# A change to a kernel

A Trainium2 kernel in raw Bass. Each change is traced through the code before it is run; then its result is given, and at the end why.

## The inputs

From the reference program:

~~~python
D_MODEL = 1024
BATCH = 1
SEQ = 256
DEPTH = 2
HEAD_DIM = 64
CONV_CH = 512
CONV_K = 3
FOX_HEADS = 8
FOX_WIDTH = FOX_HEADS * HEAD_DIM
EVEN_IN = 3 * CONV_CH + 3 * FOX_WIDTH + FOX_HEADS
Q_BLOCK = 128
NSA_GROUPS = 4
NSA_HPG = 4
NSA_HEADS = NSA_GROUPS * NSA_HPG
NSA_WIDTH = NSA_HEADS * HEAD_DIM
NSA_KV = NSA_GROUPS * HEAD_DIM
CMP_LEN = 32
CMP_STRIDE = 16
SLC_LEN = 64
SLC_TOPN = 16
WINDOW = 512
SLC_QCHUNK = 16
ODD_IN = NSA_WIDTH + 6 * NSA_KV + 3 * NSA_HEADS
REL_BUCKETS = 32
REL_MAX_DIST = 128
PEER_HEADS = 8
PEER_NKEYS = 128
PEER_EXPERTS = PEER_NKEYS * PEER_NKEYS
PEER_QDIM = 128
PEER_TOPK = 16
PEER_CHUNK = 128
N_EVEN = (DEPTH + 1) // 2
N_ODD = DEPTH // 2
EPS = 1e-6
NEG_INF = -1e30
FORCE_SCORE = 1e6
N_HEADS = D_MODEL // HEAD_DIM
SWA_Q_HEADS = N_HEADS // 2
SWA_KV_HEADS = max(1, SWA_Q_HEADS // 4)
MOBA_HEADS = N_HEADS - SWA_Q_HEADS
SWA_WIDTH = SWA_Q_HEADS * HEAD_DIM
SWA_KV_WIDTH = SWA_KV_HEADS * HEAD_DIM
MOBA_WIDTH = MOBA_HEADS * HEAD_DIM
def setup_inputs(seed=0):
    out = dict(first_inputs(seed))
    for name, value in second_inputs(seed + 1).items():
        if name != "x":
            out[name + "_2"] = value
    return out
def setup_inputs(seed=0):
    import zlib
    import numpy as np
    out = dict(_drawn_inputs(seed))
    spreads = {}
    factors = {'ada_b': 3.166,
     'even_q_g': 8.0,
     'even_k_g': 8.0,
     'odd_b_gate': 48.79,
     'odd_q_g': 8.0,
     'odd_k_g': 8.0,
     'odd_cmp_pos': 4.393,
     'ada_b_2': 2.764,
     'mix_b_in_2': 5.7,
     'attn_sinks_2': 4.736,
     'group_gain_2': 8.207,
     'rel_table': 4.234}
    for name, (base, spread) in spreads.items():
        noise = np.random.default_rng([zlib.crc32(name.encode()), seed]).standard_normal(out[name].shape)
        drawn = base * np.exp(spread * noise) if base else spread * noise
        out[name] = jnp.asarray(drawn.astype(out[name].dtype))
    for name, factor in factors.items():
        out[name] = (out[name] * factor).astype(out[name].dtype)
    return out
~~~

## The kernel

This version passes the check below. Parts that the changes do not touch are left out, as marked.

~~~python
import math
from contextlib import ExitStack
import numpy as np
import concourse.bass as bass
from concourse import mybir
F32 = mybir.dt.float32
F32R = mybir.dt.float32r
U32 = mybir.dt.uint32
ALU = mybir.AluOpType
ACT = mybir.ActivationFunctionType
AX = mybir.AxisListType
P = 128
S = 256
TT = S // P
# ... lines 15 to 18 left out
EPS = 1e-6
BIG = 1e30
FMAX = 3.0e38
UNIT = 1024
SLOTS = 4
FF = 2816
NF = FF // P
NE = 128
PH = 8
TOPK = 16
NCMP = 15
CMP_LEN = 32
# ... lines 31 to 37 stand in the diff
EARLY = 6 * KD
NVEC = 30
TW = 384
_COLS = [("ident", P), ("ones", P), ("bd", P), ("iota", P), ("cmask", TW), ("rowmask", 1),
         ("adab", NVEC * KD), ("norm", 4 * KD), ("pre", 6 * KD), ("post", 6 * KD),
         ("convw", 12), ("bf", 1), ("fqg", 1), ("fkg", 1), ("nqg", 1), ("nkg", 3),
         ("pos", 2 * CMP_LEN), ("w2", 2 * P), ("keys", 2 * NE), ("bgate", 48),
         ("mixb", 2 * 13), ("gain", 2 * KD), ("sinks", 2 * 8)]
COL = {}
_at = 0
for _n, _w in _COLS:
    COL[_n] = (_at, _w)
    _at += _w
NPAR = _at
TAB = {"rel": (0, 16), "rel2": (16, 16), "hot": (32, 512), "mask": (544, 512), "mask2": (1056, 512)}
# ... lines 53 to 64 left out
def program(nc, xT, par, tab, vrow, cond, ada, stream, outT, upto=None):
# ... lines 66 to 79 left out
    split_no = {ph: i for i, ph in enumerate(p for p in PHASES if p[:3] in ("pee", "ffn"))}
# ... lines 81 to 85 left out
    with ExitStack() as ctx:
# ... lines 87 to 90 left out
        def over(name, other, shape, at=0, dt=F32R):
            return nc.alloc_sbuf_tensor_at(name, shape, dt, offset=place[other] + 4 * at)
# ... lines 93 to 97 left out
        ps = [ctx.enter_context(nc.psum_tensor(f"ps{i}", [P, 512], F32)) for i in range(8)]
# ... lines 99 to 105 left out
        small = sb("small", [P, 64])
        arena = sb("arena", [P, NE, S])
        score = sb("score", [P, TT, 16, NE])
        whi = sb("unit_high", [P, 2, UNIT], F32R)
        pick = sb("pick", [P, 7, NE])
        flat = arena[:].rearrange("p a b -> p (a b)")
# ... lines 112 to 120 left out
        ident, ones, bd, iota = pc("ident"), pc("ones"), pc("bd"), pc("iota")
        eps = small[:, 0:1]
# ... lines 123 to 129 left out
        v_sb = cut(4 * TT * 2 * P).rearrange("p (a b) -> p a b", b=P)
# ... lines 131 to 143 left out
        gates = cut(TT * 48).rearrange("p (a b) -> p a b", a=TT)
        gsum = cut(TT * 48).rearrange("p (a b) -> p a b", a=TT)
# ... lines 146 to 168 left out
        adaw = score[:].rearrange("p a g n -> p (a g n)").rearrange("p (a n) -> p a n", a=SLOTS)
# ... lines 170 to 172 left out
        hparts = over("hidden_parts", "arena", [P, 2, NF, S], sum_at)
        cut(2 * NF * S)
        assert used[0] <= ffn_at
        vsum = small[:, 40:64].rearrange("p (v k) -> p v k", k=KD)
        r_sv = pick[:, 0:2, :].rearrange("p a b -> p (a b)").rearrange("p (g k) -> p g k", g=16)
        r_si = sb("r_si", [P, 16, TOPK], U32)
        r_sif = pick[:, 2:4, :].rearrange("p a b -> p (a b)").rearrange("p (g k) -> p g k", g=16)
        r_cv = pick[:, 4, :].rearrange("p (g k) -> p g k", g=PH)
        r_ci = sb("r_ci", [P, PH, TOPK], U32)
        r_ab = sb("r_ab", [P, 2, NE], U32)
        r_abf = pick[:, 5:7, :]
        r_out = sb("r_out", [P, TT, 3, NE])
        r_outT = sb("r_outT", [P, 3, S])
        r_sum = small[:, 8:16]
        r_rec = small[:, 16:24]
# ... lines 188 to 195 stand in the diff
        xhi = over("expert_x_high", "x", [P, KD, S])
        xlo = over("expert_x_low", "hT", [P, KD, S])
        wlo = over("unit_low", "ring", [P, SLOTS, UNIT])
        xparts = over("norm_parts", "score", [P, 2, KD, S])
        ahi = over("expert_high", "pick", [P, 2, S])
        alo = over("expert_low", "r_out", [P, 2, S])
        ysb = flat[:, NE * S - TT * D:].rearrange("p (t n) -> p t n", t=TT)
        pq = stat
        passed = sem("passed")
        params_in = sem("params_in")
        loaded = [sem(f"unit_loaded{s}") for s in range(SLOTS)]
# ... lines 207 to 266 left out
        gelu_ready = sem("gelu_ready")
# ... lines 268 to 270 left out
        routeT_ready = sem("routeT_ready")
        routeT_read = sem("routeT_read")
        column_ready = sem("column_ready")
        gates_split = sem("gates_split")
        ones_ready = sem("ones_ready")
        unit_mult = sem("unit_mult")
        x_saved = sem("x_saved")
        x_back = sem("x_back")
        hot_ready = sem("hot_ready")
        hot2_ready = sem("hot2_ready")
        g_ready = sem("g_ready")
        g_read = sem("g_read")
# ... lines 283 to 296 left out
        def wait_unit(pe, unit, it=0, per=0):
# ... lines 298 to 300 left out
        def wait_used(eng, unit, it=0, per=0):
# ... lines 302 to 307 left out
        def _(sp):
            sp.dma_start(cond_early, cond[0:1, 0:D].to_broadcast([P, D])).then_inc(c_in, 16)
# ... lines 310 to 320 left out
            with sp.Fori(1, rounds) as i:
# ... lines 322 to 331 left out
        def _(pe):
            def products(out, unit, rhs, it=0, per=0, m=P, h_from=None):
                w = slot_of(unit)
                wait_unit(pe, unit, it, per)
                for kt in range(KD):
                    if h_from is not None:
                        pe.wait_ge(h_ready, h_from + kt + 1)
                    mm = pe.matmul(out, w[:, kt, 0:m], rhs(kt), start=(kt == 0), stop=(kt == KD - 1))
                mm.then_inc(unit_done, 1)
            def products_split(out, unit, n, xh, xl, it=0, per=0, x_from=None):
                hi, lo = (w.rearrange("p (k n) -> p k n", k=KD) for w in parts_of(unit, n))
                pe.wait_ge(wlo_ready, it * per + (n + 1))
                for kt in range(KD):
# ... lines 345 to 348 left out
                    mm = pe.matmul(out, lo[:, kt, :], xh[:, kt, :], start=False, stop=(kt == KD - 1))
                mm.then_inc(unit_done, 1)
            def products_t(bank, unit, n=P, it=0, per=0, brow=None):
                w = slot_of(unit)
                wait_unit(pe, unit, it, per)
                for tt in range(TT):
                    out = bank[:, tt * n:(tt + 1) * n]
                    for kt in range(KD):
                        mm = pe.matmul(out, hT[:, kt, tt * P:(tt + 1) * P], w[:, kt, 0:n],
                                       start=(kt == 0), stop=(kt == KD - 1 and brow is None))
                    if brow is not None:
                        mm = pe.matmul(out, ones[0:1, :], brow, start=False, stop=True)
                mm.then_inc(unit_done, 1)
            def sum_squares(no):
                for kt in range(KD):
                    pe.wait_ge(sq_ready, 4 * no + kt // 2 + 1)
                    mm = pe.matmul(ps[0][:, 0:S], ones, sq[:, kt, :], start=(kt == 0), stop=(kt == KD - 1))
                mm.then_inc(ss_ready, 1)
# ... lines 367 to 370 left out
            def scores(g, k, inst):
                pe.wait_ge(neg_ready, g + k + 1)
                h = slice(inst["half"] * HD, inst["half"] * HD + HD)
                bank = ps[4 + k % 2]
                if inst["kind"] == "cmp":
                    for tt in range(TT):
                        mm = pe.matmul(bank[:, tt * NCMP:(tt + 1) * NCMP], inst["q"][h, tt * P:(tt + 1) * P],
                                       inst["k"][h, :], start=True, stop=True)
                else:
                    row = inst.get("row")
                    for tt in range(TT):
                        out = bank[:, 0:P] if tt == 0 else bank[:, P:TW]
                        n = P * (tt + 1)
                        mm = pe.matmul(out, inst["q"][h, tt * P:(tt + 1) * P], inst["k"][h, 0:n],
                                       start=True, stop=row is None)
                        if row is not None:
                            mm = pe.matmul(out, ones[0:1, :], row(n), start=False, stop=True)
                mm.then_inc(s_ready, 1)
            def turn(g, k, inst):
                bank, pr = ps[6 + k % 2], prob[:, k % 2]
                pe.wait_ge(pn_ready, g + k + 1)
                if inst["kind"] == "cmp":
                    for tt in range(TT):
                        mm = pe.transpose(bank[0:NCMP, tt * P:(tt + 1) * P], pr[:, tt * NCMP:(tt + 1) * NCMP], ident)
                else:
                    for b in range(3):
                        mm = pe.transpose(bank[:, b * P:(b + 1) * P], pr[:, b * P:(b + 1) * P], ident)
                mm.then_inc(t_ready, 1)
            def attend(g, k, inst, before=()):
# ... lines 400 to 406 left out
                if inst["kind"] == "cmp":
                    mm = pe.matmul(out, inst["v"], pT[0:NCMP, 0:S], start=begins, stop=ends)
                else:
                    pe.matmul(out, inst["v"][0], pT[:, 0:S], start=begins, stop=False)
                    mm = pe.matmul(out[:, P:S], inst["v"][1], pT[:, S:TW], start=False, stop=ends)
                if inst["last"]:
                    mm.then_inc(o_done, 1)
# ... lines 414 to 421 left out
            def spread(unit, n, it, per, f, first, last):
                hi, lo = (w.rearrange("p (k n) -> p k n", k=KD) for w in parts_of(unit, n))
                pe.wait_ge(wlo_ready, it * per + (n + 1))
                for m in range(KD):
# ... lines 426 to 428 left out
                    mm = pe.matmul(out, lo[:, m, :], hparts[:, 0, f, :], start=False, stop=last, skip_group_check=True)
                mm.then_inc(unit_done, 1)
            def spread_t(unit, n, a, it, per, first, last):
                hi, lo = parts_of(unit, n)
                pe.wait_ge(wlo_ready, it * per + (n + 1))
                for tt in range(TT):
                    toks = slice(tt * P, (tt + 1) * P)
                    for c, (act_part, w) in enumerate(((ahi, hi), (ahi, lo), (alo, hi))):
                        for b in range(2):
                            mm = pe.matmul(ps[4 + 2 * tt + b][:, :], act_part[:, a % 2, toks], w[:, b * 512:(b + 1) * 512],
                                           start=first and c == 0, stop=last and c == 2)
                mm.then_inc(unit_done, 1)
# ... lines 441 to 490 left out
            def mix1(u):
# ... lines 492 to 515 left out
                for a in range(2):
                    pe.wait_ge(blk_ready, 2 * (a + 1))
                    for q in range(4):
                        w = slot_of(u + 4 * a + q)
                        wait_unit(pe, u + 4 * a + q)
                        for l in range(8):
                            mm = pe.matmul(ps[a][:, 0:2 * NCMP], w[:, l, :], blk[:, a, q * 8 + l, :, :],
                                           start=(q == 0 and l == 0), stop=(q == 3 and l == 7))
                        mm.then_inc(unit_done, 1)
# ... lines 525 to 531 left out
                for c in range(2):
                    mm = pe.matmul(ps[1][0:NCMP, c * P:(c + 1) * P], chid[:, 1, c * NCMP:(c + 1) * NCMP],
                                   pc("w2", P, P), start=True, stop=True)
                mm.then_inc(cmp_mm, 1)
# ... lines 536 to 539 left out
                with pe.Fori(0, 2) as i:
# ... lines 541 to 548 left out
                with pe.Fori(0, 4) as i:
# ... lines 550 to 572 left out
            def hyb(ph, l, u):
# ... lines 574 to 602 left out
                with pe.Fori(0, 3) as i:
# ... lines 604 to 608 left out
                for grp in range(2):
                    for kt in range(4):
                        mm = pe.matmul(ps[grp][:, 0:S], ones, sq[:, 4 * grp + kt, :], start=(kt == 0), stop=(kt == 3))
                mm.then_inc(on_ready, 1)
                pe.wait_ge(on_ready, 6 * l + 6)
                output(u)
            def ffn(ph, no, u):
                n = split0[ph]
                with pe.Fori(0, NF // 2) as i:
# ... lines 618 to 626 left out
                with pe.Fori(0, 4) as i:
# ... lines 628 to 633 left out
            def peer(ph, l, u):
# ... lines 635 to 639 left out
                for hd in range(PH):
# ... lines 641 to 645 left out
                    for tt in range(TT):
                        for half in range(2):
                            rows_ = slice(half * HD, half * HD + HD)
                            mm = pe.matmul(ps[2 + 2 * (hd % 2) + half][:, tt * P:(tt + 1) * P],
                                           pq[rows_, hd % 2, tt * P:(tt + 1) * P], keys[rows_, :],
                                           start=True, stop=True)
                    mm.then_inc(ps_ready, 1)
                u += PH
                n = split0[ph] - NPLAIN
                with pe.Fori(0, NPLAIN // 4) as i:
                    for e in range(4):
                        pe.wait_ge(gelu_ready, i * 4 + (NE * l + e + 1))
                        products(ps[e % 2][:, 0:S], u + e, h, i, 4)
                def expert(k, it=0, per=0, x_from=None):
# ... lines 660 to 670 stand in the diff
                for k in range(NPLAIN, NPLAIN + 4):
                    expert(k, 0, 0, 4 * split_no[ph] if k == NPLAIN else None)
                with pe.Fori(0, (DIRECT - NPLAIN) // 4 - 1) as i:
# ... lines 674 to 693 stand in the diff
                pe.wait_ge(alo_ready, a + 2)
                for k in range(4):
                    spread_t(u + k, n + k, a + k, 0, 0, k == 0, False)
                with pe.Fori(0, NE // 4 - 2) as i:
                    for k in range(4, 8):
                        spread_t(u + k, n + k, a + k, i, 4, False, False)
                for k in range(NE - 4, NE):
                    spread_t(u + k, n + k, a + k, 0, 0, False, k == NE - 1)
                for b in range(2):
                    pe.wait_ge(y_act, 2 * l + b + 1)
                    pe.wait_ge(y_dve, 2 * l + b + 1)
                    for k in range(4 * b, 4 * b + 4):
                        for tt in range(TT):
                            c0 = (k % 2) * S + tt * P
                            mm = pe.transpose(ps[k // 2][:, c0:c0 + P], ysb[:, tt, k * P:(k + 1) * P], ident)
                        if k % 2:
                            mm.then_inc(y_turned, 1)
            pe.wait_ge(params_in, 48)
            for ph in phases:
                sum_squares(norm_no[ph])
                if ph == "mix0":
                    pe.wait_ge(tab_ready, 1)
                    for a, name in enumerate(("rel", "rel2")):
                        c0, w = TAB[name]
                        h0 = TAB["hot"][0]
                        mm = pe.matmul(ps[2 + a][0:16, :], tabs[0:32, c0:c0 + w], tabs[0:32, h0:h0 + 512],
                                       start=True, stop=True)
                    mm.then_inc(tab_read, 1)
# ... lines 722 to 735 left out
        def _(act):
# ... lines 737 to 742 left out
            def have(func):
                act.drain()
                nc.scalar.activation(small[:, 30:31], eps, func)
            def norm_in(no, ph):
# ... lines 747 to 759 left out
                elif ph.startswith("peer"):
                    have(ACT.Gelu_apprx_tanh)
# ... lines 762 to 784 left out
            def exps(g, k, inst):
# ... lines 786 to 788 left out
                for tt in range(TT):
                    cols = slice(tt * NCMP, (tt + 1) * NCMP) if n else (slice(0, P) if tt == 0 else slice(P, TW))
# ... lines 791 to 803 left out
            def attention(g, insts):
                exps(g, 0, insts[0])
                exps(g, 1, insts[1])
                for k, inst in enumerate(insts):
# ... lines 808 to 849 left out
            def mix1(u):
# ... lines 851 to 862 left out
                for a in range(2):
                    wait_used(act, u + 4 * a + 3)
                    nc.scalar.activation(chid[:, a, 0:2 * NCMP], ps[a][:, 0:2 * NCMP], ACT.Gelu_apprx_tanh).then_inc(cmp_h, 1)
# ... lines 866 to 873 left out
                with act.Fori(0, 2) as i:
# ... lines 875 to 880 left out
                with act.Fori(0, 4) as i:
                    attention(i * 12 + att0["mix1"], insts)
            def hyb(ph, l, u):
# ... lines 884 to 896 left out
                with act.Fori(0, 3) as i:
# ... lines 898 to 907 left out
            def ffn(ph, no, u):
                n = split0[ph]
                with act.Fori(0, NF // 2) as i:
# ... lines 911 to 920 left out
                with act.Fori(0, 5) as i:
# ... lines 922 to 924 left out
            def peer(ph, l, u):
                for hd in range(PH):
# ... lines 927 to 931 left out
                    for half in range(2):
                        c = nc.scalar.copy(score[:, :, 2 * hd + half, :],
                                           ps[2 + 2 * (hd % 2) + half][:, 0:S].rearrange("p (t n) -> p t n", t=TT))
                    c.then_inc(ps_read, 1)
                u += PH
                n = split0[ph] - NPLAIN
                act.wait_ge(x_saved, 16 * (l + 1))
                for q in range(4):
                    nc.scalar.copy(xhi[:, 2 * q:2 * q + 2, :], hT[:, 2 * q:2 * q + 2, :]).then_inc(xhi_ready, 1)
                def gelu(j):
                    wait_used(act, u + j)
                    if j >= NPLAIN - 2:
                        high(u + j + 2, n + j + 2)
                    nc.scalar.activation(arena[:, j, :], ps[j % 2][:, 0:S], ACT.Gelu_apprx_tanh).then_inc(gelu_ready, 1)
                def gelu_aside(j, it=0, per=0):
# ... lines 947 to 953 stand in the diff
                    for t in range(4):
                        nc.scalar.activation(hot[:, g % 2, 2, t, :], iota, ACT.Square, bias=oT4[:, 0, it + g // 4, g % 4, t:t + 1])
                    act.drain()
                    nc.scalar.activation(hot[:, g % 2, 2, :, :], hot_sq[:, g % 2, 2, :, :], ACT.Relu, bias=1.0,
                                         scale=-1.0).then_inc(hot2_ready, 1)
                for j in range(DIRECT):
                    gelu(j)
                    if j in EXP_AFTER:
                        tt = EXP_AFTER.index(j)
                        act.wait_ge(rexp_in, TT * l + tt + 1)
                        nc.scalar.activation(r_out[:, tt, 2, :], r_cv[:].rearrange("p g k -> p (g k)"), ACT.Exp).then_inc(rexp_out, 1)
# ... lines 965 to 979 stand in the diff
                    nc.scalar.copy(ahi[:, slot, :], arena[:, j, :]).then_inc(ahi_ready, 1)
                act.wait_ge(g_read, S // 4 * (l + 1) + GB)
                act.wait_ge(unit_mult, S // 4 * (l + 1) + 2)
                for k in range(2):
                    activations_high(k, k)
                for e in range(4):
                    wait_used(act, u + e)
                    activations_high(e + 2, e % 2)
                    high(u + e + 2, n + e + 2)
                act.wait_ge(c_late_in, 16 * (l + 1))
                nc.scalar.activation(cond_late, cond_late, ACT.Silu).then_inc(c_ready, 1)
                with act.Fori(1, NE // 4 - 1) as i:
# ... lines 992 to 1025 left out
        def _(dve):
            V = nc.vector
            def low(unit, n, it=0, per=0):
                hi, lo = parts_of(unit, n)
                dve.wait_ge(whi_ready, it * per + (n + 1))
                V.tensor_tensor(out=lo, in0=ring[:, unit % SLOTS, :], in1=hi, op=ALU.subtract).then_inc(wlo_ready, 1)
            def norm_low(ph, xl, xh):
                for q in range(4):
                    dve.wait_ge(xhi_ready, 4 * split_no[ph] + q + 1)
                    V.tensor_tensor(out=xl[:, 2 * q:2 * q + 2, :], in0=hT[:, 2 * q:2 * q + 2, :],
                                    in1=xh[:, 2 * q:2 * q + 2, :], op=ALU.subtract).then_inc(xlo_ready, 1)
            def norm_in(ph, vec, gain):
                V.scalar_tensor_tensor(out=acol[:], in0=mods[:, vec + 1, :], scalar=1.0, in1=gain, op0=ALU.add, op1=ALU.mult)
                if ph.startswith("ffn"):
                    for k in range(2):
                        low(start[ph] + k, split0[ph] + k)
# ... lines 1042 to 1044 left out
                for kt in range(KD):
                    V.scalar_tensor_tensor(out=hT[:, kt, :], in0=x[:, kt, :], scalar=acol[:, kt:kt + 1], in1=stat[:, 1],
                                           op0=ALU.mult, op1=ALU.mult).then_inc(mid_ready, 1)
            def y_of(n, bank=4):
                return ps[bank + n // 2][:, (n % 2) * S:(n % 2 + 1) * S]
            def add_plain(ph, vec):
# ... lines 1051 to 1055 left out
                for n in range(KD):
                    if turned:
                        dve.wait_ge(y_turned, 4 * int(ph[-1]) + n // 2 + 1)
                    V.scalar_tensor_tensor(out=x[:, n, :], in0=y_of(n, 0 if turned else 4), scalar=mods[:, vec + 2, n:n + 1], in1=x[:, n, :],
                                           op0=ALU.mult, op1=ALU.add).then_inc(x_ready, 1)
                dve.drain()
            def add_normed(ph, vec, post, factor):
                V.scalar_tensor_tensor(out=acol[:], in0=mods[:, vec + 2, :], scalar=factor, in1=post, op0=ALU.mult, op1=ALU.mult)
# ... lines 1064 to 1066 left out
                for n in range(KD):
                    V.scalar_tensor_tensor(out=gtmp[:, n, :], in0=y_of(n), scalar=acol[:, n:n + 1], in1=stat[:, 1],
                                           op0=ALU.mult, op1=ALU.mult)
# ... lines 1070 to 1074 left out
            def head_norm(c, out, bank, gcol, n=S, b=0):
# ... lines 1076 to 1079 left out
                V.scalar_tensor_tensor(out=out, in0=bank[:, 0:n], scalar=gcol, in1=hrec[:, 0:n],
                                       op0=ALU.mult, op1=ALU.mult).then_inc(hn_out, 1)
            def lowest(g, k, inst):
# ... lines 1083 to 1086 left out
                for tt in range(TT):
                    if inst["kind"] == "cmp":
                        cols = slice(tt * NCMP, (tt + 1) * NCMP)
                        o = (1 - tt) * P + CMP_LEN - 1
                        bias = nb[:, inst["nb"], inst["half"], o:o + 16 * (NCMP - 1) + 1:16]
                    else:
                        cols = slice(0, P) if tt == 0 else slice(P, TW)
# ... lines 1094 to 1100 left out
            def normalize(g, k, inst):
# ... lines 1102 to 1108 left out
                for tt in range(TT):
                    if inst["kind"] == "cmp":
                        cols = slice(tt * NCMP, (tt + 1) * NCMP)
                    else:
                        cols = slice(0, P) if tt == 0 else slice(P, TW)
                    gate = inst["gate"][:, tt:tt + 1] if "gate" in inst else None
                    m = V.tensor_scalar(prob[:, b, cols], prob[:, b, cols], rinv[:, b, tt:tt + 1], gate, ALU.mult,
                                        ALU.bypass if gate is None else ALU.mult)
# ... lines 1117 to 1121 left out
            def ada_unit(c, k, n, cond_row, it=0, per=0):
# ... lines 1123 to 1129 left out
                V.tensor_tensor_reduce(out=w, in0=w, in1=cond_row, scale=1.0, scalar=0.0, op0=ALU.mult, op1=ALU.add,
# ... lines 1131 to 1135 left out
            def mix0(u):
# ... lines 1137 to 1140 left out
                V.scalar_tensor_tensor(out=ftmp[0:8, 1, :], in0=ftmp[0:8, 0, :], scalar=-1.0, in1=ftmp[0:8, 0, :],
                                       op0=ALU.mult, op1=ALU.min).then_inc(logf_ready, 1)
                gq = small[:, 1:2]
                V.tensor_scalar(gq, pc("fqg"), -SCALE, None, ALU.mult)
# ... lines 1145 to 1163 left out
                V.scalar_tensor_tensor(out=ftmp[0:8, 1, :], in0=ftmp[0:8, 0, :], scalar=0.0, in1=ftmp[0:8, 3, :],
                                       op0=ALU.min, op1=ALU.subtract)
                V.memset(ftmp[0:8, 2, :], 1.0)
                dve.drain()
                V.tensor_tensor_scan(cum[0:8, :], ftmp[0:8, 2, :], ftmp[0:8, 1, :], 0.0, ALU.mult, ALU.add).then_inc(cum_ready, 1)
# ... lines 1169 to 1171 left out
                def conv_mid(r):
                    dve.wait_ge(conv_c, r + 1)
                    wait_used(dve, u + 3 * r + 1)
                    V.tensor_tensor(out=u_pad[:, 2:S + 2], in0=ps[(3 * r + 1) % 2][:, 0:S], in1=ccs, op=ALU.mult).then_inc(conv_u, 1)
                    dve.drain()
                    wc = [prm[:, w0 + 3 * r + q:w0 + 3 * r + q + 1] for q in range(3)]
                    V.tensor_scalar(conv_t[:, 0, :], u_pad[:, 0:S], wc[0], None, ALU.mult)
                    dve.drain()
                    V.scalar_tensor_tensor(out=conv_t[:, 1, :], in0=u_pad[:, 1:S + 1], scalar=wc[1], in1=conv_t[:, 0, :],
                                           op0=ALU.mult, op1=ALU.add)
                    dve.drain()
                    V.scalar_tensor_tensor(out=conv_t[:, 0, :], in0=u_pad[:, 2:S + 2], scalar=wc[2], in1=conv_t[:, 1, :],
                                           op0=ALU.mult, op1=ALU.add)
                def conv_end(r):
                    dve.drain()
                    wait_used(dve, u + 3 * r + 2)
                    V.tensor_tensor(out=oT[:, r, :], in0=ps[(3 * r + 2) % 2][:, 0:S], in1=conv_t[:, 0, :],
                                    op=ALU.mult).then_inc(conv_out, 1)
# ... lines 1190 to 1206 left out
            def mix1(u):
                hn = hn0["mix1"]
                gq = small[:, 2:3]
                V.tensor_scalar(gq, pc("nqg"), -SCALE, None, ALU.mult)
# ... lines 1211 to 1216 left out
                V.tensor_tensor(out=gsum, in0=ps[2][:, 0:TT * 48].rearrange("p (a b) -> p a b", a=TT),
                                in1=pc("bgate").unsqueeze(1).to_broadcast([P, TT, 48]), op=ALU.add).then_inc(gate_z, 1)
                dve.wait_ge(gate_s, 1)
                g3 = gates[:].rearrange("p t (h y) -> p t h y", y=3)
                V.tensor_scalar(g3[:, 0, :, 0], g3[:, 0, :, 0], pc("rowmask"), None, ALU.mult).then_inc(gate_ready, 1)
# ... lines 1222 to 1224 left out
                with dve.Fori(0, 2) as i:
                    for e in range(4):
                        head_norm(i * 4 + (hn + 5 + e), qs_all[:, i * 4 + e, :], ps[e % 2], gq, b=e % 2)
                with dve.Fori(0, 4) as i:
                    g, r = i * 12 + att0["mix1"], i * 2 + pair0["mix1"]
                    insts = [dict(half=f, kind="cmp" if kind == 0 else "full", nb=half, gate=g6[:, :, half, f, i, kind])
# ... lines 1231 to 1234 left out
                    for k, inst in enumerate(insts):
# ... lines 1236 to 1244 left out
            def hyb(ph, l, u):
                bcol = prm[:, COL["mixb"][0] + 13 * l:COL["mixb"][0] + 13 * l + 13]
                def project(out, bank, col, scale):
                    V.tensor_scalar(out, bank[:, 0:S], col, scale, ALU.add, ALU.mult).then_inc(q_ready, 1)
# ... lines 1249 to 1259 left out
                def pairs(i, more):
                    g, r = i * 4 + att0[ph], i * 2 + pair0[ph]
                    V.tensor_scalar(nsk, sk[:, i, :], -1.0, None, ALU.mult)
# ... lines 1263 to 1283 left out
                with dve.Fori(0, 3) as i:
# ... lines 1285 to 1288 left out
                for grp in range(2):
                    V.reciprocal(sq[:, grp, :], conv_t[:, grp, :])
                    dve.drain()
                    for kt in range(4):
                        n = 4 * grp + kt
                        m = V.scalar_tensor_tensor(out=oT[:, n, :], in0=oT[:, n, :], scalar=prm[:, g0 + n:g0 + n + 1],
                                                   in1=sq[:, grp, :], op0=ALU.mult, op1=ALU.mult)
                    m.then_inc(on_ready, 1)
                dve.drain()
            def ffn(ph, no, u):
                norm_low(ph, xparts[:, 1], xparts[:, 0])
                n = split0[ph]
                with dve.Fori(0, NF // 2) as i:
                    for e in range(2):
                        g, k = u + 2 * e, n + 2 * e
                        low(g + 2, k + 2, i, 4)
                        dve.wait_ge(silu_ready, i * 2 + (NF * no + e + 1))
                        wait_used(dve, g + 1, i, 4)
                        V.tensor_tensor(out=hid[:, e, :], in0=ps[2 * e + 1][:, 0:S], in1=sl[:, e, :],
                                        op=ALU.mult).then_inc(ffn_h, 1)
                        low(g + 3, k + 3, i, 4)
                        dve.wait_ge(hhi_ready, i * 2 + (NF * no + e + 1))
                        f = i * 2 + e
                        V.tensor_tensor(out=hparts[:, 1, f, :], in0=hid[:, e, :], in1=hparts[:, 0, f, :],
                                        op=ALU.subtract).then_inc(hlo_ready, 1)
                u, n = u + 2 * NF, n + 2 * NF
                with dve.Fori(0, 5) as i:
                    for e in range(4):
                        low(u + e + 2, n + e + 2, i, 4)
            def peer(ph, l, u):
                u += PH
                n = split0[ph] - NPLAIN
                steps, lows = [0], [NPLAIN]
                def step():
# ... lines 1323 to 1326 left out
                    if steps[0] >= PLAIN_STEPS:
                        low(u + lows[0], n + lows[0])
                        lows[0] += 1
# ... lines 1330 to 1334 left out
                def gates(tt):
                    dve.wait_ge(rexp_out, TT * l + tt + 1)
                    e3 = r_out[:, tt, 2, :].rearrange("p (h k) -> p h k", h=PH)
# ... lines 1338 to 1341 left out
                    V.tensor_tensor(out=e3, in0=e3, in1=r_rec.unsqueeze(2).to_broadcast([P, PH, TOPK]),
                                    op=ALU.mult).then_inc(route_ready, 1)
                dve.wait_ge(ps_read, PH * (l + 1))
                for tt in range(TT):
                    sc = score[:, tt]
# ... lines 1347 to 1366 left out
                    for h in groups(PH, 4):
                        V.tensor_tensor(out=cand[:, h], in0=sv4[:, h, 0, :].unsqueeze(2).to_broadcast([P, TOPK, TOPK]),
                                        in1=sv4[:, h, 1, :].unsqueeze(1).to_broadcast([P, TOPK, TOPK]), op=ALU.add)
# ... lines 1370 to 1392 left out
                    V.tensor_tensor(out=r_cv, in0=r_cv, in1=r_sum.unsqueeze(2).to_broadcast([P, PH, TOPK]),
                                    op=ALU.subtract).then_inc(rexp_in, 1)
                    dve.drain()
                    assert EXP_AFTER[tt] + 1 <= lows[0] <= EXP_AFTER[tt] + 3, (tt, lows[0])
                    si4 = r_sif.rearrange("p (h w) k -> p h w k", w=2)
                    for w in range(2):
                        for c in range(0, PH, 2):
                            k0 = c * TOPK
                            V.tensor_tensor(out=eq, in0=r_abf[:, w, k0:k0 + 2 * TOPK].unsqueeze(2).to_broadcast([P, 2 * TOPK, TOPK]),
                                            in1=iota[:, 0:TOPK].unsqueeze(1).to_broadcast([P, 2 * TOPK, TOPK]), op=ALU.is_equal)
                            dve.drain()
                            for h in range(2):
                                part = eq[:, h * TOPK:(h + 1) * TOPK, :]
                                V.tensor_tensor(out=part, in0=part,
                                                in1=si4[:, c + h, w, :].unsqueeze(1).to_broadcast([P, TOPK, TOPK]), op=ALU.mult)
                            dve.drain()
                            V.tensor_reduce(r_out[:, tt, w, k0:k0 + 2 * TOPK], eq, AX.X, ALU.add)
# ... lines 1410 to 1465 stand in the diff
                def activations_low(j, k, it=0, per=0):
                    dve.wait_ge(ahi_ready, it * per + (k + 1))
                    V.tensor_tensor(out=alo[:, k % 2, :], in0=arena[:, j, :], in1=ahi[:, k % 2, :],
                                    op=ALU.subtract).then_inc(alo_ready, 1)
                def turn(it, cc, more=True, late=False):
                    m = EARLY + 96 * l
                    q = -1
                    for e in range(32):
                        k = e + 2
                        if more or k < 32:
                            activations_low(it * 32 + k, a + k, it, 32)
                            low(u + k, n + k, it, 32)
# ... lines 1478 to 1488 left out
                    turn(1, 0)
                    turn(2, 1)
                else:
                    with dve.Fori(1, 3) as i:
                        turn(i, 1)
                turn(3, 1, False)
                wait_used(dve, u + NE - 1)
                for b in range(2):
                    V.tensor_copy(ysb[:, 1, b * 512:(b + 1) * 512], ps[6 + b][:]).then_inc(y_dve, 1)
            V.memset(eps, EPS)
            V.memset(small[:, 4:5], 0.0).then_inc(neg_ready, 2)
# ... lines 1500 to 1506 stand in the diff
            dve.sem_inc(g_ready, 2)
            V.memset(small[:, 24:25], 0.0).then_inc(setup_done, 1)
            dve.wait_ge(c_ready, 1)
            for k in range(KD):
                ada_unit(0, k, k, cond_early)
            dve.wait_ge(params_in, 48)
            ada_take(0, 0)
            h0 = TAB["hot"][0]
            V.tensor_scalar(tabs[0:32, h0:h0 + 512], tabs[0:32, h0:h0 + 512], -1.0, None, ALU.mult).then_inc(tab_ready, 1)
            for k in range(KD):
                ada_unit(1, k, KD + k, cond_early)
                if k == 3:
                    dve.wait_ge(tab_read, 1)
                    for a, name in enumerate(("mask", "mask2")):
# ... lines 1521 to 1548 left out
        def _(pool):
            G = nc.gpsimd
# ... lines 1551 to 1561 left out
            def mix1():
                for a in range(2):
                    pool.wait_ge(kv_raw, 2 * a + 2)
                    for c in range(2):
                        src = kcv[:, 2 * a + c, :]
                        toks = bass.AP(src.tensor, src.offset, [list(src.ap[0]), [1, CMP_LEN], [16, NCMP]])
                        G.tensor_tensor(out=blk[:, a, :, c, :], in0=toks,
                                        in1=pc("pos", a * CMP_LEN, CMP_LEN).unsqueeze(2).to_broadcast([P, CMP_LEN, NCMP]),
# ... lines 1570 to 1572 left out
                for i in range(4):
                    for half in range(2):
# ... lines 1575 to 1577 left out
                        G.tensor_copy(qs[:, half, :], qs_all[:, i * 2 + half, :]).then_inc(q_staged, 1)
# ... lines 1579 to 1581 left out
                    pool.dma_start(vr[0:1, :, :, :], vrow).then_inc(vr_in, 16)
                for i in range(4):
                    for e in range(2):
                        pool.wait_ge(o_read, i * 2 + (e + pair0[ph] - 1))
                        for f in range(2):
                            bias(e, f, i + (16 + 4 * f) if e == 0 else i * 2 + (24 + f))
            def peer(ph, l):
                pool.wait_ge(x_ready, KD * phases.index(ph))
                pool.dma_start(x_home, x[:]).then_inc(x_saved, 16)
                G.memset(arena[:, DIRECT:NE, :], 1.0).then_inc(ones_ready, 1)
                if l == 0:
                    for c in range(8):
# ... lines 1594 to 1607 stand in the diff
                pool.dma_start(cond_late, cond.to_broadcast([P, 2 * D])).then_inc(c_late_in, 16)
                pool.dma_start(x[:], x_home).then_inc(x_back, 16)
                pool.wait_ge(g_read, S // 4 * (l + 1) + GB)
                m = EARLY + 96 * l
                for q in range(SLOTS):
                    pool.dma_start(adaw[:, q], ada[m + q]).then_inc(ada_late[q], 16)
                with pool.Fori(0, 96 // SLOTS - 1) as i:
                    for q in range(SLOTS):
                        pool.wait_ge(ada_used, i * SLOTS + (m + q + 1))
                        pool.dma_start(adaw[:, q], ada[i * SLOTS + (m + SLOTS + q)]).then_inc(ada_late[q], 16)
            def bias_out():
                pool.wait_ge(tab_ready, 2)
# ... lines 1620 to 1633 left out
norm_no_h = {ph: i for i, ph in enumerate(PHASES)}
# ... lines 1635 to 1693 left out
def bias_constants():
    dist = 255 - np.arange(512)
    hot = ((buckets(dist)[None] == np.arange(32)[:, None]) & (dist >= 0)[None]).astype(np.float32)
# ... lines 1697 to 1700 left out
    return hot, mask, mask2
def packed_params(a):
# ... lines 1703 to 1718 left out
    parts = {
        "ident": np.eye(P, dtype=f), "ones": np.ones((P, P), f), "bd": block_diagonal(np.ones((HD, HD), f)),
        "iota": np.broadcast_to(t.astype(f), (P, P)), "cmask": cmask,
# ... lines 1722 to 1734 left out
def packed_tables(a):
    hot, mask, mask2 = bias_constants()
    out = np.zeros((32, NTAB), np.float32)
    for name, v in (("rel", a["rel_table"]), ("rel2", a["rel_bias_2"]), ("hot", hot), ("mask", mask), ("mask2", mask2)):
# ... lines 1739 to 1766 left out
~~~

## The check

Each version is built for the chip and then run in the instruction-level simulator with its race detector on. The run must end, and the outputs must be finite and agree with the reference within bounds. A version can fail by a data race, a semaphore race, a deadlock, NaN or inf, wrong values, a read of memory that it has not written, or a refusal by the build. The simulator fills memory that was never written with NaN and refuses most reads of bytes that still belong to an earlier tile.

## Change 1, to the kernel above

~~~diff
--- before.py
+++ after.py
@@ -31,7 +31,8 @@
 GB = 4
 NPLAIN = 16
 DIRECT = 64
-BEFORE = 4
+BEFORE = 8
+SINGLE = 48
 PLAIN_STEPS = 38
 EXP_AFTER = (15, 51)
 FIRST = 2 * KD
@@ -188,8 +189,9 @@
         eq = r_outT[:].rearrange("p w t -> p (w t)")[:, 0:2 * TOPK * TOPK].rearrange("p (n c) -> p n c", c=TOPK)
         hot = over("one_hots", "score", [P, 2, 3, 4, NE])
         hot_sq = hot[:].bitcast(F32)
-        hot_j = over("column_hots", "score", [P, 4, NE], at=2 * 3 * 4 * NE, dt=F32)
-        gel = over("unit_gelu", "score", [P, 2, S], at=(2 * 3 + 1) * 4 * NE, dt=F32)
+        hot_j = over("column_hots", "score", [P, 2, 4, NE], at=2 * 3 * 4 * NE, dt=F32)
+        gel = [ps[6 + k][:, 0:S] for k in range(2)]
+        route_j, route_g = ps[2][:, 0:S], ps[2][:, S:2 * S]
         gate_hi = over("gate_high", "r_si", [P, S])
         gate_h = gate_hi[:].bitcast(F32)
         gate_lo = over("gate_low", "r_ab", [P, S], dt=F32)
@@ -660,11 +662,11 @@
                     pe.wait_ge(gelu_ready, it * per + (NE * l + k + 1))
                     products_split(ps[k % 2][:, 0:S], u + k, n + k, xhi, xlo, it, per, x_from)
                 def gate(g, it=0, per=0):
-                    pe.wait_ge(hot_ready, it * per + (S // 4 * l + g + 2))
+                    pe.wait_ge(hot_ready, it * per + (S // 4 * l + g + 3))
                     pe.wait_ge(hot2_ready, it * per + (S // 4 * l + g + 1))
-                    pe.wait_ge(g_read, it * per + (S // 4 * l + g + 1))
+                    pe.wait_ge(g_read, it * per + (S // 4 * l + g + 3))
                     for t in range(4):
-                        out = ps[4 + g % GB][:, t * NE:(t + 1) * NE]
+                        out = ps[4 + g % 2][:, t * NE:(t + 1) * NE]
                         pe.matmul(out, hot[:, g % 2, 2, t, :], hot[:, g % 2, 0, t, :], start=True, stop=False)
                         mm = pe.matmul(out, hot[:, g % 2, 2, t, :], hot[:, g % 2, 1, t, :], start=False, stop=True)
                     mm.then_inc(g_ready, 1)
@@ -674,20 +676,21 @@
                     for e in range(4):
                         expert(NPLAIN + 4 + e, i, 4)
                 for k in range(DIRECT, DIRECT + BEFORE):
-                    if k == DIRECT + BEFORE - 1:
+                    if k == DIRECT + 4:
                         for tt in range(TT):
                             pe.wait_ge(route_ready, TT * l + tt + 1)
-                            for w in range(3):
-                                mm = pe.transpose(ps[2][:, w * P:(w + 1) * P] if tt == 0 else ps[3][:, w * P:(w + 1) * P],
-                                                  r_out[:, tt, w, :], ident)
-                            mm.then_inc(routeT_ready, 1)
+                            for w, out in enumerate((ps[4][:, 0:S], route_j, route_g)):
+                                mm = pe.transpose(out[:, tt * P:(tt + 1) * P], r_out[:, tt, w, :], ident)
+                        mm.then_inc(routeT_ready, 1)
                     expert(k)
-                with pe.Fori(0, (NE - DIRECT - BEFORE) // 4) as i:
+                with pe.Fori(0, SINGLE // 4) as i:
                     for e in range(4):
                         expert(DIRECT + BEFORE + e, i, 4)
                         gate(e, i, 4)
-                for g in range(NE - DIRECT - BEFORE, S // 4):
-                    gate(g)
+                for e in range(NE - DIRECT - BEFORE - SINGLE):
+                    expert(DIRECT + BEFORE + SINGLE + e)
+                    gate(SINGLE + 2 * e)
+                    gate(SINGLE + 2 * e + 1)
                 u += NE
                 n += NE
                 a = NE * l
@@ -947,7 +950,7 @@
                     wait_used(act, u + j, it, per)
                     high(u + j + 2, n + j + 2, it, per)
                     act.wait_ge(unit_mult, it * per + (S // 4 * l + j - DIRECT + 1))
-                    nc.scalar.activation(gel[:, j % 2, :], ps[j % 2][:, 0:S], ACT.Gelu_apprx_tanh).then_inc(gelu_ready, 1)
+                    nc.scalar.activation(gel[j % 2], ps[j % 2][:, 0:S], ACT.Gelu_apprx_tanh).then_inc(gelu_ready, 1)
                 oT4 = r_outT[:].rearrange("p w (c b t) -> p w c b t", b=GB, t=4)
                 def rows_hot(g, it=0, per=0):
                     act.wait_ge(g_ready, it * per + (S // 4 * l + g + 1))
@@ -965,15 +968,19 @@
                         have(ACT.Gelu_apprx_tanh)
                 for j in range(DIRECT, DIRECT + BEFORE):
                     gelu_aside(j)
-                act.wait_ge(routeT_read, TT * (l + 1))
-                for g in range(2):
-                    rows_hot(g)
-                with act.Fori(0, (NE - DIRECT - BEFORE) // 4) as i:
+                    if j == DIRECT + 4:
+                        act.wait_ge(routeT_read, l + 1)
+                        rows_hot(0)
+                    if j == DIRECT + 5:
+                        rows_hot(1)
+                with act.Fori(0, SINGLE // 4) as i:
                     for e in range(4):
                         gelu_aside(DIRECT + BEFORE + e, i, 4)
                         rows_hot(e + 2, i, 4)
-                for g in range(S // 4 - 2, S // 4):
-                    rows_hot(g)
+                for e in range(NE - DIRECT - BEFORE - SINGLE):
+                    gelu_aside(DIRECT + BEFORE + SINGLE + e)
+                    for g in range(SINGLE + 2 * e + 2, min(SINGLE + 2 * e + 4, S // 4)):
+                        rows_hot(g)
                 u += NE
                 n += NE
                 def activations_high(j, slot):
@@ -1410,56 +1417,55 @@
                             dve.drain()
                             step()
                 gates(1)
-                while lows[0] < DIRECT + BEFORE:
+                while lows[0] < DIRECT + 2:
                     step()
                 def unit_times(j, it=0, per=0):
                     dve.wait_ge(gelu_ready, it * per + (NE * l + j + 3))
-                    V.tensor_tensor(out=arena[:, it * per + j, :], in0=gel[:, j % 2, :], in1=arena[:, it * per + j, :],
+                    V.tensor_tensor(out=arena[:, it * per + j, :], in0=gel[j % 2], in1=arena[:, it * per + j, :],
                                     op=ALU.mult).then_inc(unit_mult, 1)
                 def weigh(g, it=0, per=0):
                     dve.wait_ge(g_ready, it * per + (S // 4 * l + g + 3))
                     a = arena[:].rearrange("p j (c b t) -> p j c b t", b=GB, t=4)[:, :, it + g // GB, g % GB, :]
-                    V.tensor_tensor(out=a, in0=ps[4 + g % GB][:].rearrange("p (t j) -> p j t", t=4), in1=a,
+                    V.tensor_tensor(out=a, in0=ps[4 + g % 2][:].rearrange("p (t j) -> p j t", t=4), in1=a,
                                     op=ALU.mult).then_inc(g_read, 1)
-                dve.wait_ge(ones_ready, l + 1)
-                unit_times(DIRECT)
-                low(u + DIRECT + 4, n + DIRECT + 4)
-                for tt in range(TT):
-                    dve.wait_ge(routeT_ready, TT * l + tt + 1)
-                    toks = slice(tt * P, (tt + 1) * P)
-                    V.tensor_copy(r_outT[:, 1:3, toks], ps[2 + tt][:, P:3 * P].rearrange("p (w t) -> p w t", w=2))
-                    V.tensor_scalar(r_outT[:, 0, toks], ps[2 + tt][:, 0:P], -1.0, None, ALU.mult)
-                    dve.drain()
-                    V.tensor_copy(small[:, 61:62], r_outT[:, 0, tt * P:tt * P + 1]).then_inc(routeT_read, 1)
-                V.tensor_copy(gate_hi[:], r_outT[:, 2, :])
-                dve.drain()
-                V.tensor_tensor(out=gate_lo[:], in0=r_outT[:, 2, :], in1=gate_h, op=ALU.subtract).then_inc(gates_split, 1)
-                oT4 = r_outT[:].rearrange("p w (c b t) -> p w c b t", b=GB, t=4)
                 def columns_hot(g, it=0, per=0):
                     dve.wait_ge(hot_ready, it * per + (S // 4 * l + g + 1))
-                    V.tensor_tensor(out=hot_j[:], in0=iota.unsqueeze(1).to_broadcast([P, 4, NE]),
-                                    in1=oT4[:, 1, it + g // GB, g % GB, :].unsqueeze(2).to_broadcast([P, 4, NE]),
-                                    op=ALU.is_equal).then_inc(column_ready, 1)
-                for g in range(2):
-                    columns_hot(g)
-                unit_times(DIRECT + 1)
-                low(u + DIRECT + 5, n + DIRECT + 5)
-                for j in range(2, BEFORE):
-                    unit_times(DIRECT + j)
+                    V.tensor_tensor(out=hot_j[:, g % 2], in0=iota.unsqueeze(1).to_broadcast([P, 4, NE]),
+                                    in1=route_j.rearrange("p (c b t) -> p c b t", b=GB, t=4)[:, it + g // GB, g % GB, :]
+                                    .unsqueeze(2).to_broadcast([P, 4, NE]), op=ALU.is_equal).then_inc(column_ready, 1)
+                dve.wait_ge(ones_ready, l + 1)
+                for j in range(DIRECT, DIRECT + BEFORE):
+                    low(u + j + 2, n + j + 2)
+                    unit_times(j)
+                    if j == DIRECT + 2:
+                        dve.wait_ge(routeT_ready, l + 1)
+                        V.tensor_scalar(r_outT[:, 0, :], ps[4][:, 0:S], -1.0, None, ALU.mult)
+                        V.tensor_copy(gate_hi[:], route_g)
+                        dve.drain()
+                        V.tensor_copy(small[:, 61:62], r_outT[:, 0, 0:1]).then_inc(routeT_read, 1)
+                    if j == DIRECT + 3:
+                        V.tensor_tensor(out=gate_lo[:], in0=route_g, in1=gate_h, op=ALU.subtract).then_inc(gates_split, 1)
+                        for g in range(2):
+                            columns_hot(g)
                 dve.drain()
-                with dve.Fori(0, (NE - DIRECT - BEFORE) // 4) as i:
+                with dve.Fori(0, SINGLE // 4) as i:
                     for e in range(4):
                         weigh(e, i, 4)
                         low(u + DIRECT + BEFORE + e + 2, n + DIRECT + BEFORE + e + 2, i, 4)
+                        columns_hot(e + 2, i, 4)
                         dve.drain()
                         unit_times(DIRECT + BEFORE + e, i, 4)
-                        columns_hot(e + 2, i, 4)
                         dve.drain()
-                for g in range(NE - DIRECT - BEFORE, S // 4):
-                    if g + 2 < S // 4:
-                        columns_hot(g + 2)
-                    weigh(g)
-                dve.drain()
+                for e in range(NE - DIRECT - BEFORE - SINGLE):
+                    for g in range(SINGLE + 2 * e, SINGLE + 2 * e + 2):
+                        weigh(g)
+                        if g + 2 < S // 4:
+                            columns_hot(g + 2)
+                        if g % 2 == 0:
+                            low(u + DIRECT + BEFORE + SINGLE + e + 2, n + DIRECT + BEFORE + SINGLE + e + 2)
+                    dve.drain()
+                    unit_times(DIRECT + BEFORE + SINGLE + e)
+                    dve.drain()
                 u += NE
                 n += NE
                 a = NE * l
@@ -1500,7 +1506,7 @@
             V.memset(small[:, 5:6], 0.0).then_inc(ffn_h, 2)
             V.memset(small[:, 6:7], 0.0).then_inc(gelu_ready, 2)
             V.memset(small[:, 7:8], 0.0).then_inc(g_read, GB)
-            V.memset(small[:, 3:4], 0.0).then_inc(hot_ready, 1)
+            V.memset(small[:, 3:4], 0.0).then_inc(hot_ready, 2)
             dve.sem_inc(unit_mult, 2)
             for semaphore in (hn_std, o_read):
                 dve.sem_inc(semaphore, 1)
@@ -1594,14 +1600,13 @@
                         rows4 = bias_rows[4 * c:4 * c + 4]
                         src = bass.AP(rows4.tensor, rows4.offset + P - 1, [[512, 4], [-1, P], [1, TW]])
                         pool.dma_start(bias_tiles[4 * c:4 * c + 4], src).then_inc(bias_shifted, 16)
-                pool.wait_ge(routeT_read, TT * (l + 1))
                 pool.wait_ge(gates_split, l + 1)
                 parts = [gate_hi[:].bitcast(F32), gate_lo[:]]
                 for g in range(S // 4):
                     pool.wait_ge(g_ready, S // 4 * l + g + 1)
                     pool.wait_ge(column_ready, S // 4 * l + g + 1)
                     for w in range(2):
-                        m = G.tensor_tensor(out=hot[:, g % 2, w, :, :], in0=hot_j[:],
+                        m = G.tensor_tensor(out=hot[:, g % 2, w, :, :], in0=hot_j[:, g % 2],
                                             in1=parts[w][:, 4 * g:4 * g + 4].unsqueeze(2).to_broadcast([P, 4, NE]), op=ALU.mult)
                     m.then_inc(hot_ready, 1)
                 pool.wait_ge(unit_done, start[ph] + PH + NE)
~~~

### Trace

1. Hunks in order.
 - Constants: `BEFORE` goes 4 to 8, and `SINGLE = 48` is new.
 - Buffers: `hot_j` becomes [P, 2, 4, NE] over `score`. `gel` moves to ps[6] and ps[7], columns 0:256. `route_j` and `route_g` are the halves of ps[2].
 - PE `gate`: waits `hot_ready` g+3 and `g_read` g+3; output bank is ps[4 + g % 2].
 - PE schedule: transposes at k = 68 into ps[4] and ps[2], one `routeT_ready`; a loop of 48 single gates, then a tail with two gates per expert.
 - ACT: `gel[j % 2]`, `routeT_read` l+1, `rows_hot(0)` and `rows_hot(1)` after units 68 and 69, new tail.
 - DVE: `lows` stops at DIRECT + 2; `columns_hot` reads PSUM into `hot_j[:, g % 2]`; new pre-loop, loop and tail.
 - Prime: `hot_ready` by 2.
 - Pool: the `routeT_read` wait is removed, and it reads `hot_j[:, g % 2]`.

2. Space and extents. `score` holds 2·16·128 = 4096 words per partition. `hot` is 2·3·4·128 = 3072, and `hot_j` is 1024 at 3072, ending at exactly 4096. `gel` has left that region, so nothing overlaps. `route_j` split by b=4, t=4 gives c = 16, and the largest index is 63 // 4 = 15. Each PSUM view fits 512 columns.

3. Operand legality. The Trainium skill's PSUM page allows VectorE at most one tensor input from PSUM. `unit_times`: `gel` in PSUM, `arena` in SBUF. `columns_hot`: `iota` in SBUF, `route_j` in PSUM. `gate_lo`: `route_g` in PSUM, `gate_h` in SBUF. `weigh`: one bank plus `arena`. ACT writes `gel`, viewed from a bank declared F32, so it is a 4-byte write. Pool reads `hot_j`, `gate_hi` and `gate_lo`, all in SBUF, so GpSimd never touches PSUM. All are legal.

4. Trip counts. Pre-loop units are 64..71, the loop gives 72..119 with gates 0..47, and the tail has 128-64-8-48 = 8 experts, 120..127, with gates 48..63. All three engines agree. ACT rows: 0 and 1 before, 2..49 in the loop, 50..63 in the tail (e = 7 gives an empty range). DVE columns: 0, 1, then 2..49, then 50..63 by `if g + 2 < S // 4`. Pool does 64 groups. Each sequence is complete and without repeats.

5. Do the `low` calls cover every unit once? The pre-loop handles j+2 = 66..73, the loop 74..121, the tail 122..129. The old code also ended at 68+3+2+56 = 129. The start depends on `while lows[0] < DIRECT + 2` exiting at 66. Could `lows[0]` already exceed it? The assert bounds it by 54 in tt = 1 before eight (w, c) passes, each ending in a visible `step()`, giving at most 62. Some lines of `gates` are left out, and they would need four or more further steps to matter; nothing printed shows them.

6. `hot_ready` with prime 2. `gate(g)` needs g+3, so Pool has finished g+1 groups, including g. `columns_hot(g)` needs g+1, so groups through g-2 are done and `hot_j[:, g % 2]` is free. For g = 0 and 1 the prime suffices. At l = 1 the base is 64+2, the same arithmetic. Pool waits `g_ready` g+1 with prime 2: gate g-2 is done, so `hot[:, g % 2]` is free. Its `column_ready` wait g+1 covers the fill.

7. Gate banks. `g_read` starts at GB = 4, and `gate(g)` waits g+3, so at least g-1 weighs are done, that is through g-2, the last reader of bank g % 2. g = 1 waits 4 and gets it. g = 50 waits 53, so 49 weighs, 0..48. `weigh(g)` waits `g_ready` g+3, meaning gate g is complete. While PE fills the other bank, DVE reads this one, so no bank is shared at once.

8. `gel` banks. `gelu_aside(j)` waits `unit_mult` j-63 with prime 2, so units through j-2 have been multiplied and ps[6 + j % 2] is free. `unit_times(j)` waits `gelu_ready` j+3, so gelu j is finished. Does other peer work use ps[6] or ps[7]? Scores use ps[2]..ps[5], experts ps[0] and ps[1], gates ps[4] and ps[5]. `spread_t` uses ps[4]..ps[7] but first waits `alo_ready`; behind that stand `ahi_ready` and ACT's waits for all `g_read` and `unit_mult`. Ordered.

9. Route banks. PE transposes at k = 68, each `tt` after its own `route_ready` count; those follow DVE's `ps_read` wait, so the score copies out of ps[2] and ps[4] are over. The last transpose carries `routeT_ready`, and the tensor engine page says matmuls complete in order, so one increment covers all six. DVE reads after `routeT_ready` l+1. ps[2] is not written again until the y transposes, which wait `y_dve`, later in DVE order. ps[4] is next written by `gate(0)`, which needs `hot2_ready`, hence `rows_hot(0)`, hence `routeT_read`; that increment sits on a copy behind `dve.drain()` after the ps[4] read. A third party on ps[2] would matter, but no printed line has one.

10. Does dropping Pool's `routeT_read` wait expose data? Pool needs the gate halves and columns. `gate_hi` is written at j = 66 before a drain; `gate_lo` reads it at j = 67 and increments `gates_split`. Both halves are visible to Pool by that count. `r_outT[:, 1:3]` is no longer written, and its old readers now use `route_j`, `route_g`. ACT uses slot 0 only, which DVE writes. `hot` writes over `score` follow DVE's routing through `routeT_read` (ACT) and `gates_split` (Pool).

11. Deadlock at the start. DVE at 66 does `low(68)`, `unit_times(66)`, then waits for the transposes. PE reaches them after expert 67, whose low part came at j = 65 and whose gelu requirement is gelu 65. No cycle. Expert 68 has `low(68)`. ACT at 68 needs unit 66 multiplied, before DVE's wait, then `routeT_read`. DVE at 67 needs gelu 67, earlier on ACT. Columns 0 and 1 need only the prime.

12. Loop, first trip: PE expert 72 needs low 72 (j = 70) and gelu 70. `gate(0)` needs Pool group 0 and rows 0. DVE `weigh(0)`, then `low(74)` needs ACT's `high` in `gelu_aside(72)`, placed before its `unit_mult` wait. `columns_hot(2)` needs group 0. Rows 2 need gate 0. Gate 2 comes after expert 74, whose low is already issued and whose gelu 72 needs only unit 70. Middle trips repeat with offset. i = 11, e = 3 ends at expert 119, gate 47, columns 49, rows 49.

13. Tail, e = 0: PE gates 48 and 49 have rows and columns through 49. `gate(49)` needs weighs through 47. DVE `weigh(48)`, `columns_hot(50)` needs group 48, `low(122)` needs `gelu_aside(120)`, `weigh(49)`, `columns_hot(51)` needs group 49, which needs gate 47. Gate 50 waits for rows 50, which need gate 48. At e = 7 no columns or rows remain; `low(129)` follows unit 127's `high`. The order closes.

14. Same-engine hazards on `arena`. `weigh` touches all j for four tokens, `unit_times` one j for all tokens. In the loop a drain stands after the columns and another after `unit_times`. In the tail the two weighs cover disjoint tokens, and drains surround `unit_times`; a drain precedes the loop. The ones fill is awaited first. Multiplication order differs only by rounding.

15. Weighing: the riskiest new access is the gate bank reuse with only two banks while ps[4] also carries the transposed rows. `pe.wait_ge(g_read, ... + g + 3)` and the `routeT_read` chain close it. No printed fault remains; the residual risk lies in left-out `step` placement and register-indexed PSUM reads. The forecast is a pass.

Verdict before the run: it passes the check (chance of passing: 85 in 100).

### Result

The version passed the check. It also gave the right result on a Trainium2 chip.

## Why change 1 passed

A near version failed with a data race:

~~~text
PsumBankConflict: PSUM bank conflict (core 0): Activation WRITE(ps3) and the earlier DVE READ(ps3) both use PSUM bank 3, partitions 0-31, and nothing orders them: the earlier instruction is DVE instruction #641 and engine Activation is only synchronized with DVE instructions through #639.
Prior Instruction I-10546 : DVE TensorTensor wait:S[gelu_ready]>=67 out=[dt.float32@arena_set+16384:[[32768, 128], [1, 256]]] in=[dt.float32@ps3_set:[[512, 128], [1, 256]], dt.float32@arena_set+16384:[[32768, 128], [1, 256]]] op=AluOpType.mult  update:S[unit_mult]++1
[cut]
~~~

From that version to this one:

~~~diff
--- before.py
+++ after.py
@@ -191,5 +191,5 @@
         hot_sq = hot[:].bitcast(F32)
         hot_j = over("column_hots", "score", [P, 2, 4, NE], at=2 * 3 * 4 * NE, dt=F32)
-        gel = ps[3][:].rearrange("p (a b) -> p a b", a=2)
+        gel = [ps[6 + k][:, 0:S] for k in range(2)]
         route_j, route_g = ps[2][:, 0:S], ps[2][:, S:2 * S]
         gate_hi = over("gate_high", "r_si", [P, S])
@@ -665,7 +665,7 @@
                     pe.wait_ge(hot_ready, it * per + (S // 4 * l + g + 3))
                     pe.wait_ge(hot2_ready, it * per + (S // 4 * l + g + 1))
-                    pe.wait_ge(g_read, it * per + (S // 4 * l + g + 1))
+                    pe.wait_ge(g_read, it * per + (S // 4 * l + g + 3))
                     for t in range(4):
-                        out = ps[4 + g % GB][:, t * NE:(t + 1) * NE]
+                        out = ps[4 + g % 2][:, t * NE:(t + 1) * NE]
                         pe.matmul(out, hot[:, g % 2, 2, t, :], hot[:, g % 2, 0, t, :], start=True, stop=False)
                         mm = pe.matmul(out, hot[:, g % 2, 2, t, :], hot[:, g % 2, 1, t, :], start=False, stop=True)
@@ -951,5 +951,5 @@
                     high(u + j + 2, n + j + 2, it, per)
                     act.wait_ge(unit_mult, it * per + (S // 4 * l + j - DIRECT + 1))
-                    nc.scalar.activation(gel[:, j % 2, :], ps[j % 2][:, 0:S], ACT.Gelu_apprx_tanh).then_inc(gelu_ready, 1)
+                    nc.scalar.activation(gel[j % 2], ps[j % 2][:, 0:S], ACT.Gelu_apprx_tanh).then_inc(gelu_ready, 1)
                 oT4 = r_outT[:].rearrange("p w (c b t) -> p w c b t", b=GB, t=4)
                 def rows_hot(g, it=0, per=0):
@@ -1422,10 +1422,10 @@
                 def unit_times(j, it=0, per=0):
                     dve.wait_ge(gelu_ready, it * per + (NE * l + j + 3))
-                    V.tensor_tensor(out=arena[:, it * per + j, :], in0=gel[:, j % 2, :], in1=arena[:, it * per + j, :],
+                    V.tensor_tensor(out=arena[:, it * per + j, :], in0=gel[j % 2], in1=arena[:, it * per + j, :],
                                     op=ALU.mult).then_inc(unit_mult, 1)
                 def weigh(g, it=0, per=0):
                     dve.wait_ge(g_ready, it * per + (S // 4 * l + g + 3))
                     a = arena[:].rearrange("p j (c b t) -> p j c b t", b=GB, t=4)[:, :, it + g // GB, g % GB, :]
-                    V.tensor_tensor(out=a, in0=ps[4 + g % GB][:].rearrange("p (t j) -> p j t", t=4), in1=a,
+                    V.tensor_tensor(out=a, in0=ps[4 + g % 2][:].rearrange("p (t j) -> p j t", t=4), in1=a,
                                     op=ALU.mult).then_inc(g_read, 1)
                 def columns_hot(g, it=0, per=0):
~~~

The place most likely to break was the move of `gel` from SBUF to PSUM. ScalarE writes unit j while VectorE may still read unit j-1. `act.wait_ge(unit_mult, ...)` with its prime of 2 promises only that unit j-2 has been multiplied.

The near version held both halves in ps[3]. Its message names the DVE `TensorTensor` waiting `gelu_ready` >= 67 and reading `arena` from 16384 = 64·256, so it is `unit_times(64)`. The ACT write is likely that of `gelu_aside(65)`, whose `unit_mult` wait is 2, met by the prime. The columns differ but the bank and the partitions are shared. The rule comes from the message and from the Trainium skill's PSUM page: two engines on one bank and quadrant need an order, whatever the address.

`gel = [ps[6 + k][:, 0:S] for k in range(2)]` gives the neighbours separate banks, and reuse of one bank is then ordered by the j-2 wait. ps[6] and ps[7] are free because the gates shrink to `ps[4 + g % 2]`, and `g_read` at g+3 with a prime of 4 means that weighs through g-2 are done. `spread_t`, the next printed user of those banks in this phase, stands behind the final `g_read` and `unit_mult` waits.

The trace in hindsight. Steps 7 and 8 decided it: gate reuse after weigh g-2, `gel` reuse after unit j-2.
Step 5, "four or more further steps": from 62, four reach 66, which is still the wanted start; five are needed.
Step 10, "`r_outT[:, 1:3]` is no longer written": `eq` covers words 0:512, so slot 1 is still written during routing, harmlessly.
Step 5 rested partly on left-out lines of `gates`. The pass on simulator and chip settles that doubt and the one in step 15 over PSUM reads at loop-indexed columns.

To carry over. When a two-slot buffer between ScalarE and VectorE moves into PSUM, check that the slots lie in different banks, since a wait that frees only the slot two turns back leaves the neighbour's access unordered. Then check that the banks' former user has a reuse wait fitted to its smaller ring.
